# A change to a kernel

A Trainium2 kernel in raw Bass. Each change is traced through the code before it is run; then its result is given, and at the end why.

## The inputs

From the reference program:

~~~python
D_MODEL = 1024
BATCH = 1
SEQ = 256
DEPTH = 2
HEAD_DIM = 64
N_RET_HEADS = 8
N_MOBA_HEADS = 8
RET_WIDTH = N_RET_HEADS * HEAD_DIM
MOBA_WIDTH = N_MOBA_HEADS * HEAD_DIM
RET_CHUNK = 128
MOBA_BLOCK = 256
MOBA_TOPK = 3
MOBA_Q_BLOCK = 64
GMLP_CHUNK = 128
GMLP_GROUPS = 8
GMLP_WIDTH = 2 * D_MODEL
FFN_HIDDEN = 4 * D_MODEL
ROPE_THETA = 10000.0
LN_EPS = 1e-5
N_EVEN = (DEPTH + 1) // 2
N_ODD = DEPTH // 2
DEEPNORM_ALPHA = (2 * DEPTH) ** 0.25
DEEPNORM_BETA = (8 * DEPTH) ** -0.25
IN_COLS = 4 * RET_WIDTH + 3 * MOBA_WIDTH
IN_SPLITS = [RET_WIDTH * i for i in range(1, 5)] + [4 * RET_WIDTH + MOBA_WIDTH * i for i in range(1, 3)]
kernel_name = "retnet_moba_gmlp_deepnorm_hybrid"
_drawn_inputs = setup_inputs
def setup_inputs(seed: int = 0) -> dict:
    key = jax.random.key(seed)
    ks = jax.random.split(key, 18)
    f32 = jnp.float32
    nrm = lambda k, shape, scale: jax.random.normal(k, shape, f32) * scale
    x = jax.random.normal(ks[0], (BATCH, SEQ, D_MODEL), f32)
    offset = jax.random.randint(ks[1], (BATCH, 1), 0, 4096, dtype=jnp.int32)
    positions = offset + jnp.arange(SEQ, dtype=jnp.int32)[None, :]
    return {
        "x": x,
        "positions": positions,
        "ln_gain": 1.0 + nrm(ks[2], (DEPTH, 2, D_MODEL), 0.02),
        "ln_bias": nrm(ks[3], (DEPTH, 2, D_MODEL), 0.02),
        "mix_w_in": nrm(ks[4], (N_EVEN, D_MODEL, IN_COLS), D_MODEL ** -0.5),
        "ret_gn_gain": 1.0 + nrm(ks[5], (N_EVEN, RET_WIDTH), 0.02),
        "mix_w_out": nrm(ks[6], (N_EVEN, RET_WIDTH + MOBA_WIDTH, D_MODEL), (RET_WIDTH + MOBA_WIDTH) ** -0.5 * DEEPNORM_BETA),
        "gmlp_w_uv": nrm(ks[7], (N_ODD, D_MODEL, 2 * GMLP_WIDTH), D_MODEL ** -0.5),
        "gmlp_b_uv": nrm(ks[8], (N_ODD, 2 * GMLP_WIDTH), 0.02),
        "gmlp_ln_gain": 1.0 + nrm(ks[9], (N_ODD, GMLP_WIDTH), 0.02),
        "gmlp_ln_bias": nrm(ks[10], (N_ODD, GMLP_WIDTH), 0.02),
        "gmlp_w_s": nrm(ks[11], (N_ODD, GMLP_GROUPS, GMLP_CHUNK, GMLP_CHUNK), GMLP_CHUNK ** -0.5),
        "gmlp_b_s": 1.0 + nrm(ks[12], (N_ODD, GMLP_GROUPS, GMLP_CHUNK), 0.02),
        "gmlp_w_out": nrm(ks[13], (N_ODD, GMLP_WIDTH, D_MODEL), GMLP_WIDTH ** -0.5 * DEEPNORM_BETA),
        "ffn_w_in": nrm(ks[14], (DEPTH, D_MODEL, FFN_HIDDEN), D_MODEL ** -0.5),
        "ffn_w_out": nrm(ks[15], (DEPTH, FFN_HIDDEN, D_MODEL), FFN_HIDDEN ** -0.5 * DEEPNORM_BETA),
    }
def setup_inputs(seed=0):
    import zlib
    import numpy as np
    out = dict(_drawn_inputs(seed))
    spreads = {}
    factors = {'ret_gn_gain': 23.74,
     'gmlp_b_uv': 8.0,
     'gmlp_ln_gain': 43.006,
     'gmlp_ln_bias': 46.394,
     'gmlp_b_s': 31.0}
    for name, (base, spread) in spreads.items():
        noise = np.random.default_rng([zlib.crc32(name.encode()), seed]).standard_normal(out[name].shape)
        drawn = base * np.exp(spread * noise) if base else spread * noise
        out[name] = __import__('jax').numpy.asarray(drawn.astype(out[name].dtype))
    for name, factor in factors.items():
        out[name] = (out[name] * factor).astype(out[name].dtype)
    return out
~~~

## The kernel

This version passes the check below. Parts that the changes do not touch are left out, as marked.

~~~python
from contextlib import ExitStack
import numpy as np
import concourse.bass as bass
from concourse import mybir
F32 = mybir.dt.float32
F32R = mybir.dt.float32r
I32 = mybir.dt.int32
ALU = mybir.AluOpType
ACT = mybir.ActivationFunctionType
AX_X = mybir.AxisListType.X
P = 128
SEQ = 256
NT = SEQ // P
D = 1024
KD = D // P
HALF_D = D // 2
# ... lines 17 to 27 left out
ALPHA = float((2 * 2) ** 0.25)
QK_SCALE = float(HD) ** -0.5
MASKED = -3.0e38
LNS = 4
PIECES = 4
PW = D // PIECES
EVENTS = NT * PIECES
# ... lines 35 to 40 stand in the diff
HALF = UNIT // 2
SLOTS = 4
LOOK = 6
N_PROJ, N_OUT, N_FF, N_GV, N_GU, N_GO = 14, 4, 16, 8, 8, 8
U_PROJ = 0
U_OUT = U_PROJ + N_PROJ
U_FA = U_OUT + N_OUT
U_FB = U_FA + N_FF
U_GV = U_FB + N_FF
U_GU = U_GV + N_GV
# ... lines 51 to 54 left out
QB, KB, VB, QA, KA, VA, GA = range(7)
GROUP_COLUMN = [4 * RW, 5 * RW, 6 * RW, 0, RW, 2 * RW, 3 * RW]
ROTATED = (QB, KB, QA, KA)
def split_bits(value, bits, parts):
    out, rest = [], float(value)
    for n in range(parts):
        if n == parts - 1:
            out.append(float(np.float32(rest)))
# ... lines 63 to 70 left out
class Count:
    def __init__(self, eng, sem):
        self.eng, self.sem, self.n = eng, sem, 0
    def inc(self, ins):
        ins.then_inc(self.sem, 1)
        self.n += 1
        return self.n
    def wait(self, n=None):
        self.eng.wait_ge(self.sem, self.n if n is None else n)
def build(nc, x, positions, ln_gain, ln_bias, mix_w_in, ret_gn_gain, mix_w_out, gmlp_w_uv,
# ... lines 81 to 83 left out
    with ctx:
        def sb(name, shape, dt=F32):
            return ctx.enter_context(nc.sbuf_tensor(name, shape, dt))
        def sem(name):
            return ctx.enter_context(nc.semaphore(name))
# ... lines 89 to 91 left out
        xt_high = sb("xt_high", [P, KD, SEQ], F32R)
        xt_low = sb("xt_low", [P, KD, SEQ], F32R)
        ht_high = sb("ht_high", [P, 4, SEQ], F32R)
        ht_low = sb("ht_low", [P, 4, SEQ], F32R)
        resid = sb("resid", [P, NT, D])
        work = sb("work", [P, NT, D])
        ident = sb("ident", [P, P])
        ones = sb("ones", [P, P])
# ... lines 100 to 115 left out
        causal = area(15360, 3 * P)
# ... lines 117 to 133 left out
        vn_tile = work[:, 0, 0:512].rearrange("p (s t c) -> p s t c", s=2, t=NT)
        mixed = work[:, 0, 512:1024].rearrange("p (s c) -> p s c", s=2)
        u_tile = work[:, 1, :].rearrange("p (s c) -> p s c", s=4)
        used_cols = [0]
        def cols(n):
            a = used_cols[0]
            used_cols[0] += n
            return small[:, a:a + n]
        pos_f = cols(NT)
        mx = cols(2 * HEADS)
        neg_mx = cols(2 * HEADS)
        p_sum = cols(2 * HEADS)
        p_inv = cols(2 * HEADS)
# ... lines 147 to 153 stand in the diff
        v_mv = cols(2 * NT)
        v_rstd = cols(NT)
# ... lines 156 to 161 stand in the diff
        w_used = sem("w_used")
        x_landed = [sem(f"x_landed{q}") for q in range(PIECES)]
        rope_in_landed = sem("rope_in_landed")
        freq_landed = sem("freq_landed")
        decay_landed = sem("decay_landed")
# ... lines 167 to 176 left out
        ones_ready = sem("ones_ready")
        dve_step = sem("dve_step")
        half_pi_ready = sem("half_pi_ready")
# ... lines 180 to 184 left out
        xt_low_ready = sem("xt_low_ready")
# ... lines 186 to 202 left out
        gate_silu = sem("gate_silu")
# ... lines 204 to 210 left out
        y_done = sem("y_done")
# ... lines 212 to 237 left out
        w1_v = [ffn_w_in[l].rearrange("(k p) n -> p k n", p=P) for l in range(2)]
        w2_v = [ffn_w_out[l].rearrange("(k p) n -> p k n", p=P) for l in range(2)]
        def wide(tile, slot):
            return tile[:, slot, :].rearrange("p (k n) -> p k n", k=4)
        def tall(tile, slot, half):
# ... lines 243 to 251 stand in the diff
            act.wait_ge(raw_landed[half % (2 * SLOTS)], 16 * (u // SLOTS + 1 + i))
            if half >= 2 * SLOTS:
                act.wait_ge(w_used, half - 2 * SLOTS + 1 + 8 * i)
            nc.scalar.activation(flat(w_high, u % SLOTS, h), flat(raw, u % SLOTS, h),
                                 ACT.Copy).then_inc(w_high_ready, 1)
        def split_low(dve, unit_base, j, i=0):
            u, h = unit_base + j // 2, j % 2
            dve.wait_ge(w_high_ready, 2 * unit_base + j + 1 + 8 * i)
            nc.vector.tensor_tensor(flat(w_low, u % SLOTS, h), flat(raw, u % SLOTS, h),
                                    flat(w_high, u % SLOTS, h), ALU.subtract).then_inc(w_low_ready, 1)
        total_halves = 2 * UNITS
        def ahead(step, eng, unit_base, j, i=0):
            half = 2 * unit_base + j + LOOK
            if isinstance(i, int):
                half, i = half + 8 * i, 0
            if half < total_halves:
                step(eng, half // 2, half % 2, i)
        block = ctx.enter_context(nc.Block())
        @block.sync
        def _(sp):
            def load(half, i, src):
                if half >= 2 * SLOTS:
                    sp.wait_ge(w_low_ready, half - 2 * SLOTS + 1 + 8 * i)
# ... lines 275 to 277 left out
                sp.dma_start(dst, src).then_inc(raw_landed[half % (2 * SLOTS)], 16)
# ... lines 279 to 286 left out
            def load_tables(ln):
                if ln == 0:
                    sp.wait_ge(ret_decayed, HEADS)
                else:
                    sp.wait_ge(ln_done, EVENTS * ln)
# ... lines 292 to 295 left out
            for j in range(2 * N_PROJ):
                if j < PIECES:
                    s = slice(j * PW, (j + 1) * PW)
                    sp.dma_start(resid[:, :, s], x_v[:, :, s]).then_inc(x_landed[j], 16)
# ... lines 300 to 326 left out
            with sp.Fori(0, N_GV // 4) as i:
                for j in range(8):
                    c = GW + (2 * i + j // 4) * RW
                    load(2 * U_GV + j, i, w_uv_v[:, 2 * (j % 4):2 * (j % 4) + 2, bass.ds(c, RW)])
# ... lines 331 to 336 left out
            for t in range(NT):
                for n in range(2):
                    sp.wait_ge(ln_done, EVENTS * (LNS - 1) + OUT_ORDER.index((t, 2 * n + 1)) + 1)
                    s = slice(n * HALF_D, (n + 1) * HALF_D)
                    sp.dma_start(out_v[:, t, s], resid[:, t, s]).then_inc(out_written[2 * t + n], 16)
            for s in out_written:
                sp.wait_ge(s, 16)
# ... lines 344 to 357 stand in the diff
                .then_inc(consts_ready, 1)
            lower = causal[:, P:3 * P]
            nc.gpsimd.affine_select(out=lower, in_=lower, compare_op=ALU.is_ge, fill=MASKED, base=0,
                                    pattern=[[0, 2], [-1, P]], channel_multiplier=1) \
                .then_inc(consts_ready, 1)
            def angle_part(n):
                w = NT * ROPE_HALF
                return work[:, 0, n * w:(n + 1) * w].rearrange("p (t f) -> p t f", t=NT)
            def angles():
                pool.wait_ge(rope_in_landed, 16)
                step.inc(nc.gpsimd.tensor_copy(pos_f, pos_i[:, :]))
                pool.wait_ge(freq_landed, 16)
                step.wait()
                for t in range(NT):
                    step.inc(nc.gpsimd.tensor_scalar(ang[:, t, :], freq[:, :], pos_f[:, t:t + 1], None, ALU.mult))
                step.wait()
                magic = 1.5 * 2.0 ** 23
                for level, parts in ((24, 6), (12, 5), (0, 4)):
                    period = 2.0 * np.pi * 2.0 ** level
                    step.inc(nc.gpsimd.tensor_scalar(turns[:, :, :], ang[:, :, :], float(1.0 / period), magic,
                                                     ALU.mult, ALU.add))
                    step.wait()
                    step.inc(nc.gpsimd.tensor_scalar(turns[:, :, :], turns[:, :, :], magic, None, ALU.subtract))
# ... lines 381 to 392 left out
            for r in range(len(ROTATED)):
                for t in range(NT):
# ... lines 395 to 397 left out
                    nc.gpsimd.tensor_tensor(qk_n[r % 2][:, t, :], work[:, t, 0:RW],
                                            work[:, t, RW:2 * RW], ALU.add).then_inc(rope_added, 1)
            pool.wait_ge(gain_landed, 16)
            for t in range(NT):
                pool.wait_ge(gate_silu, t + 1)
# ... lines 403 to 423 left out
        @block.scalar
        def _(act):
            def ln_scalar(ln, t):
                act.wait_ge(ln_var, NT * ln + t + 1)
                nc.scalar.activation(ln_rstd[:, t:t + 1], ln_rstd[:, t:t + 1], ACT.Sqrt) \
                    .then_inc(ln_std, 1)
# ... lines 430 to 436 stand in the diff
                    act.wait_ge(qk_turned, NT * ROTATED.index(g) + t + 1)
                    nc.scalar.activation(qk_t[g][:, :, t * P:(t + 1) * P],
                                         ps_m[:, 2 * (g % 2) + t, :].rearrange("p (k c) -> p k c", k=4),
                                         ACT.Copy).then_inc(qk_t_ready, 1)
            def v_out(g):
                act.wait_ge(w_used, 4 * (g + 1))
                for t in range(NT):
                    nc.scalar.activation(v_n[g][:, t, :], ps_m[:, 2 * (g % 2) + t, :],
                                         ACT.Copy).then_inc(v_ready, 1)
            def exps(batch):
                act.wait_ge(moba_max, batch + 1)
                for h in range(4 * batch, 4 * batch + 4):
                    for t, s in ((1, slice(0, 2 * P)), (0, slice(2 * P, 3 * P))):
                        c = t * HEADS + h
                        nc.scalar.activation(p_moba[:, h, s], p_moba[:, h, s], ACT.Exp,
                                             bias=neg_mx[:, c:c + 1], scale=QK_SCALE,
                                             accum_out=p_sum[:, c:c + 1]).then_inc(moba_exp, 1)
            def p_out(h):
                act.wait_ge(p_turned, h + 1)
                nc.scalar.activation(p_moba[:, h, :], ps_y[:, h % 4, 0:3 * P], ACT.Copy) \
# ... lines 457 to 462 left out
            for j in range(2 * N_PROJ):
                ahead(split_high, act, 0, j)
                if j == 1:
                    act.wait_ge(angles_ready, 1)
                    act.wait_ge(half_pi_ready, 1)
# ... lines 468 to 473 left out
                    for s in (slice(0, ROPE_HALF), slice(ROPE_HALF, HD)):
                        nc.scalar.activation(cos2[:, :, s], turns[:, :, :], ACT.Sin, bias=half_pi,
                                             scale=-1.0).then_inc(rope_tab_ready, 1)
# ... lines 477 to 487 left out
                if j == 22:
                    for t in range(NT):
                        act.wait_ge(c_turned, t + 1)
                        nc.scalar.activation(ht_high[:, :, t * P:(t + 1) * P],
                                             ps_y[:, t, :].rearrange("p (k c) -> p k c", k=4), ACT.Copy) \
# ... lines 493 to 497 left out
            act.wait_ge(w_used, 4 * (GA + 1))
            for t in range(NT):
                nc.scalar.activation(gate[:, t, :], ps_m[:, 2 * (GA % 2) + t, :], ACT.Silu) \
                    .then_inc(gate_silu, 1)
            for j in range(2):
                ahead(split_high, act, U_OUT, j)
            for t in range(NT):
                act.wait_ge(c_turned, NT + t + 1)
                nc.scalar.activation(xt_high[:, 0:4, t * P:(t + 1) * P],
                                     ps_m[:, 2 + t, :].rearrange("p (k c) -> p k c", k=4), ACT.Copy) \
                    .then_inc(c_high_ready, 1)
            for j in range(2, 4):
                ahead(split_high, act, U_OUT, j)
            def tail(ln, unit_base):
                ahead(split_high, act, unit_base, 0)
                ln_scalar(ln, 0)
                if ln == LNS - 1:
# ... lines 515 to 523 stand in the diff
            def tall_stage(unit_base, n, tile_base, finish, ready, after_first=None):
                def tile(i, j):
                    ahead(split_high, act, unit_base, j, i)
                    if isinstance(i, int) and 8 * i + j == 2 * n - 1:
                        for k in range(2):
                            hidden_high(k, ready, 2 * (unit_base + n))
                    act.wait_ge(w_used, 2 * unit_base + 8 * i + j + 1)
                    finish(i, j, ps_m[:, j % 4, 0:SEQ]).then_inc(act_out, 1)
                bodies = n // 4
                first = 0
                if after_first is not None:
# ... lines 535 to 537 left out
                    first = 1
                with act.Fori(first, bodies - 1) as i:
# ... lines 540 to 543 left out
            def relu_tile(i, j, bank):
                return nc.scalar.activation(hidden[:, bass.ds(8 * i + j, 1), :].rearrange("p a b -> p (a b)"),
                                            bank, ACT.Relu)
            def hidden_high(n, ready, half, i=0):
                act.wait_ge(hidden_ready, ready + n + 1 + 8 * i)
                act.wait_ge(w_used, half + n - 4 + 1 + 8 * i)
# ... lines 550 to 565 left out
            def small_tables():
                act.wait_ge(ws_turned, 3)
                nc.scalar.activation(cols48[:, :], ps_y[:, 2, 0:3 * GM], ACT.Copy).then_inc(ws_t_ready, 1)
# ... lines 569 to 584 left out
            for j in range(2 * N_GU):
                ahead(split_high, act, U_GU, j)
# ... lines 587 to 589 left out
                act.wait_ge(w_used, 2 * U_GU + j + 1)
                if j >= 4:
                    act.wait_ge(hidden_ready, FM + j - 3)
                nc.scalar.activation(u_tile[:, j % 4, :], ps_m[:, j % 4, 0:SEQ], ACT.Gelu_apprx_tanh,
                                     bias=cols48[:, j:j + 1]).then_inc(act_out, 1)
            rows_stage(2, U_GO, GM, FM)
            tall_stage(U_FC, N_FF, FM + GM, relu_tile, FM + GM)
            rows_stage(3, U_FD, FM, FM + GM)
        @block.vector
        def _(dve):
            step = Count(dve, dve_step)
            def xt_piece(turned, e, order):
# ... lines 602 to 629 stand in the diff
                t, q = order[e]
                s = slice(q * PW, (q + 1) * PW)
                return step.inc(nc.vector.scalar_tensor_tensor(
                    out=work[:, t, s], in0=work[:, t, s], scalar=ln_mv[:, 2 * t:2 * t + 1],
                    in1=ln_tab[:, 0, s], op0=ALU.subtract, op1=ALU.mult))
            def scale(ln, e, order, centred):
                t, q = order[e]
                s = slice(q * PW, (q + 1) * PW)
                dve.wait_ge(ln_std, NT * ln + t + 1)
                step.wait(centred)
                nc.vector.scalar_tensor_tensor(out=resid[:, t, s], in0=work[:, t, s],
# ... lines 641 to 674 stand in the diff
                        xt_piece(0, NT * q + t, IN_ORDER)
                split_low(dve, 0, j)
            def rope(g):
                dve.wait_ge(w_used, 4 * (g + 1))
                r = ROTATED.index(g)
                if r == 0:
                    dve.wait_ge(rope_tab_ready, 4)
                for t in range(NT):
                    if r > 0:
                        dve.wait_ge(rope_added, NT * (r - 1) + t + 1)
                    src = ps_m[:, 2 * (g % 2) + t, :].rearrange("p (h d) -> p h d", h=HEADS)
                    a = work[:, t, 0:RW].rearrange("p (h d) -> p h d", h=HEADS)
                    b = work[:, t, RW:2 * RW].rearrange("p (h d) -> p h d", h=HEADS)
                    wide_cos = cos2[:, t:t + 1, :].to_broadcast([P, HEADS, HD])
                    wide_sin = sin2[:, t:t + 1, :].to_broadcast([P, HEADS, HD])
                    nc.vector.tensor_tensor(a, src, wide_cos, ALU.mult).then_inc(rope_products, 1)
                    for to, of in ((slice(0, ROPE_HALF), slice(ROPE_HALF, HD)),
                                   (slice(ROPE_HALF, HD), slice(0, ROPE_HALF))):
                        nc.vector.tensor_tensor(b[:, :, to], src[:, :, of], wide_sin[:, :, to],
                                                ALU.mult).then_inc(rope_products, 1)
# ... lines 695 to 731 left out
            def group_statistics():
                dve.wait_ge(ret_out, 1)
                for t in range(NT):
                    for h in range(HEADS):
                        c = 6 * (t * HEADS + h)
                        step.inc(nc.vector.bn_stats(gn_stats[:, c:c + 6], ps_m[:, 2 + t, h * HD:(h + 1) * HD]))
                step.wait()
                for c in range(2 * HEADS):
                    step.inc(nc.vector.bn_aggr(gn_mv[:, 2 * c:2 * c + 2], gn_stats[:, 6 * c:6 * c + 6]))
                step.wait()
                rstd_of(gn_pairs[:, :, 1], gn_rstd).then_inc(gn_var, 1)
            def group_norm():
                for t in range(NT):
                    y = y_ret[:, t, :].rearrange("p (h d) -> p h d", h=HEADS)
                    s = slice(t * HEADS, (t + 1) * HEADS)
                    step.inc(nc.vector.tensor_tensor(y, ps_m[:, 2 + t, :].rearrange("p (h d) -> p h d", h=HEADS),
                                                     per_head(gn_pairs[:, s, 0]), ALU.subtract))
                dve.wait_ge(gn_std, 1)
                step.wait()
                for t in range(NT):
                    y = y_ret[:, t, :].rearrange("p (h d) -> p h d", h=HEADS)
# ... lines 753 to 764 stand in the diff
                    moba_mask(1)
                if j == 20:
                    moba_output()
                if j == 22:
                    for t in range(NT):
                        dve.wait_ge(c_high_ready, t + 1)
                        nc.vector.tensor_tensor(ht_low[:, :, t * P:(t + 1) * P],
                                                ps_y[:, t, :].rearrange("p (k c) -> p k c", k=4),
                                                ht_high[:, :, t * P:(t + 1) * P], ALU.subtract) \
# ... lines 774 to 785 left out
            for j in range(2):
                ahead(split_low, dve, U_OUT, j)
            for t in range(NT):
                dve.wait_ge(c_high_ready, NT + t + 1)
                nc.vector.tensor_tensor(xt_low[:, 0:4, t * P:(t + 1) * P],
                                        ps_m[:, 2 + t, :].rearrange("p (k c) -> p k c", k=4),
                                        xt_high[:, 0:4, t * P:(t + 1) * P], ALU.subtract) \
                    .then_inc(c_low_ready, 1)
            for j in range(2, 4):
                ahead(split_low, dve, U_OUT, j)
            def tail(ln, unit_base):
                ahead(split_low, dve, unit_base, 0)
                layer_norm(ln, 2 * unit_base + 4)
                for j in range(1, 4):
                    ahead(split_low, dve, unit_base, j)
            tail(0, U_OUT + 2)
            def tall_stage(unit_base, n):
                with dve.Fori(0, n // 4) as i:
                    for j in range(8):
                        ahead(split_low, dve, unit_base, j, i)
            def hidden_low(n, seen, i=0):
                dve.wait_ge(ht_high_ready, seen + n + 1 + 8 * i)
                src = hidden[:, n, :] if isinstance(i, int) and i == 0 else \
                    hidden[:, bass.ds(8 * i + n, 1), :].rearrange("p a b -> p (a b)")
                nc.vector.tensor_tensor(ht_low[:, n % 4, :], src, ht_high[:, n % 4, :], ALU.subtract) \
                    .then_inc(ht_low_ready, 1)
            def rows_stage(ln, unit_base, tiles, seen, between=None):
# ... lines 813 to 815 left out
                if loops > 1:
                    with dve.Fori(0, loops) as i:
                        for j in range(8):
                            ahead(split_low, dve, unit_base, j, i)
                            hidden_low(j + 2, seen, i)
                if between is not None:
                    between()
                for n in range(8 * loops if loops > 1 else 0, tiles - 4):
                    ahead(split_low, dve, unit_base, n)
# ... lines 825 to 828 left out
            def spatial_table():
# ... lines 830 to 832 left out
                for m in range(GM):
                    g = m // 2
                    bank = 3 if g < 4 else 0
# ... lines 836 to 843 left out
            with dve.Fori(0, N_GV // 4) as i:
                for j in range(8):
                    ahead(split_low, dve, U_GV, j, i)
                    if j % 4 == 3:
                        g = j // 4
                        dve.wait_ge(w_used, 2 * U_GV + 8 * i + j + 1)
# ... lines 850 to 863 left out
            def normalise(m):
                for t in range(NT):
                    nc.vector.tensor_scalar(vn_tile[:, m % 2, t, :], v_gate[:, t, m * P:(m + 1) * P],
                                            v_mv[:, 2 * t:2 * t + 1], v_rstd[:, t:t + 1],
                                            ALU.subtract, ALU.mult).then_inc(vn_ready, 1)
            def mix(m):
                dve.wait_ge(hidden_ready, FM - 1 + m)
                nc.vector.scalar_tensor_tensor(
                    out=mixed[:, m % 2, :].rearrange("p (t c) -> p t c", t=NT),
                    in0=ps_y[:, m % 4, 0:SEQ].rearrange("p (t c) -> p t c", t=NT),
# ... lines 874 to 879 left out
            for m in range(GM):
                ahead(split_low, dve, U_GU, m)
# ... lines 882 to 888 left out
        @block.tensor
        def _(pe):
            def turn(bank, src, n=4):
                for c in range(n):
                    last = nc.tensor.transpose(bank[:, c * P:(c + 1) * P], src[:, c * P:(c + 1) * P], ident[:, :])
# ... lines 894 to 917 stand in the diff
                for t in range(NT):
                    turn_piece(0, NT * q + t, IN_ORDER)
            pe.wait_ge(consts_ready, 1)
            turn_input(0)
            turn_input(1)
            def turn_qk(g):
                r = ROTATED.index(g)
                for t in range(NT):
                    pe.wait_ge(rope_added, NT * r + t + 1)
                    turn(ps_m[:, 2 * (g % 2) + t, :], qk_n[r % 2][:, t, :]).then_inc(qk_turned, 1)
            def scores_moba(pair):
                for h in (2 * pair, 2 * pair + 1):
                    rows = slice((h % 2) * HD, (h % 2 + 1) * HD)
                    if h >= 4:
                        pe.wait_ge(moba_masked, h - 3)
                    q, k = qk_t[QB][rows, pair, :], qk_t[KB][rows, pair, :]
                    bank = ps_y[:, h % 4, :]
                    nc.tensor.matmul(bank[:, 0:2 * P], q[:, P:2 * P], k[:, 0:2 * P], start=True, stop=True)
                    nc.tensor.matmul(bank[:, 2 * P:3 * P], q[:, 0:P], k[:, 0:P], start=True, stop=True) \
                        .then_inc(moba_scores, 1)
            def scores_ret(pair):
                for h in (2 * pair, 2 * pair + 1):
# ... lines 940 to 943 left out
                    bank = ps_y[:, h % 4, :]
# ... lines 945 to 947 left out
            def turn_p(h):
# ... lines 949 to 953 left out
                turn(ps_y[:, h % 4, :], p_moba[:, h, :], 3).then_inc(p_turned, 1)
            def values_moba():
                pe.wait_ge(v_ready, NT)
                pe.wait_ge(p_t_ready, HEADS)
                for h in range(HEADS):
# ... lines 959 to 962 left out
                    mm = nc.tensor.matmul(ps_y[:, 2, c], w[:, 2 * P:3 * P], v_n[VB][:, 0, c],
                                          start=True, stop=True)
                mm.then_inc(moba_out, 1)
            def values_ret():
                pe.wait_ge(v_ready, 2 * NT)
                for h in range(HEADS):
# ... lines 969 to 973 left out
                    mm = nc.tensor.matmul(ps_m[:, 3, c], w[:, 2 * P:3 * P], v_n[VA][:, 1, c],
                                          start=False, stop=True)
                mm.then_inc(ret_out, 1)
            def turn_moba_output():
                for t in range(NT):
                    pe.wait_ge(y_moba_ready, t + 1)
                    turn(ps_y[:, t, :], y_moba[:, t, :]).then_inc(c_turned, 1)
            pair_read = {VB: (qk_t_ready, NT), QA: (qk_t_ready, 2 * NT), KA: (v_ready, NT),
                         VA: (qk_t_ready, 3 * NT), GA: (qk_t_ready, 4 * NT)}
            for j in range(2 * N_PROJ):
# ... lines 984 to 986 left out
                if g == 0:
                    if q in (1, 2):
                        turn_input(q + 1)
                    pe.wait_ge(xt_low_ready, pieces_in(IN_ORDER, q))
                pe.wait_ge(w_low_ready, j + 1)
                wide_half((j // 2) % SLOTS, q, [ps_m[:, 2 * (g % 2) + t, :] for t in range(NT)]) \
                    .then_inc(w_used, 1)
                if j in (5, 9, 17, 21):
                    turn_qk((QB, KB, None, QA, KA)[(j - 5) // 4])
# ... lines 996 to 1011 left out
                    pe.wait_ge(c_low_ready, NT)
                    scores_ret(0)
                    scores_ret(1)
                if j == 24:
                    scores_ret(2)
# ... lines 1017 to 1053 stand in the diff
                if j == 1:
                    for t in range(NT):
                        pe.wait_ge(y_ret_ready, t + 1)
                        turn(ps_m[:, 2 + t, :], y_ret[:, t, :]).then_inc(c_turned, 1)
            pe.wait_ge(c_low_ready, 2 * NT)
            rows_tail(0, U_OUT + 2, lambda j: (xt_high[:, j, :], xt_low[:, j, :]), lambda j: None)
            def tall_products(slot, half, bank, ks=range(KD)):
                hi, lo = tall(w_high, slot, half), tall(w_low, slot, half)
                for k in ks:
                    nc.tensor.matmul(bank, hi[:, k, :], xt_high[:, k, :], start=(k == 0), stop=False)
                    nc.tensor.matmul(bank, hi[:, k, :], xt_low[:, k, :], start=False, stop=False)
                    mm = nc.tensor.matmul(bank, lo[:, k, :], xt_high[:, k, :], start=False, stop=(k == KD - 1))
                return mm
            def tall_stage(unit_base, n, tile_base, ln, after_first=None):
                def tile(i, j):
                    pe.wait_ge(w_low_ready, 2 * unit_base + 8 * i + j + 1)
                    if not (isinstance(i, int) and tile_base + 8 * i + j < 4):
                        pe.wait_ge(act_out, tile_base + 8 * i + j - 3)
                    tall_products((unit_base + j // 2) % SLOTS, j % 2, ps_m[:, j % 4, 0:SEQ]) \
                        .then_inc(w_used, 1)
# ... lines 1074 to 1076 left out
                pe.wait_ge(w_low_ready, 2 * unit_base + 3)
                for q in range(PIECES):
                    pe.wait_ge(xt_low_ready, EVENTS * (ln + 1) + pieces_in(LN_ORDER, q))
                    for j in range(3):
                        mm = tall_products((unit_base + j // 2) % SLOTS, j % 2, ps_m[:, j, 0:SEQ],
                                           (2 * q, 2 * q + 1))
                        if q == PIECES - 1:
                            mm.then_inc(w_used, 1)
# ... lines 1085 to 1093 left out
            def rows_stage(ln, unit_base, tiles, seen, between=None):
                def ready(j, i=0):
                    pe.wait_ge(ht_low_ready, seen + j + 1 + 8 * i)
                for j in range(4):
                    pe.wait_ge(w_low_ready, 2 * unit_base + j + 1)
# ... lines 1099 to 1103 left out
                if loops > 1:
                    with pe.Fori(0, loops) as i:
                        for j in range(4, 12):
                            pe.wait_ge(w_low_ready, 2 * unit_base + 8 * i + j + 1)
                            ready(j, i)
                            rows_half(unit_base, j, (ht_high[:, j % 4, :], ht_low[:, j % 4, :]), False)
                for j in range(4 + (8 * loops if loops > 1 else 0), tiles - 4):
                    pe.wait_ge(w_low_ready, 2 * unit_base + j + 1)
                    ready(j)
                    rows_half(unit_base, j, (ht_high[:, j % 4, :], ht_low[:, j % 4, :]), False)
                if between is not None:
                    pe.wait_ge(spatial_add_ready, GM)
                rows_tail(ln, unit_base + tiles // 2 - 2, lambda j: (ht_high[:, j, :], ht_low[:, j, :]),
                          lambda j: ready(tiles - 4 + j))
            def row_sum_products():
                pe.wait_ge(ones_ready, 1)
                pe.wait_ge(ws_t_ready, 3)
                for b, bank in ((0, 3), (1, 0)):
                    nc.tensor.matmul(ps_m[:, bank, :], ones[:, :],
                                     ws_t[:, 4 * b:4 * b + 4, :].rearrange("p g c -> p (g c)"),
                                     start=True, stop=True).then_inc(row_sums, 1)
            def turn_small():
                pe.wait_ge(ws_masked, 1)
                for b in range(2):
                    turn(ps_y[:, b, :], ws_n[:, 4 * b:4 * b + 4, :].rearrange("p g c -> p (g c)")) \
                        .then_inc(ws_turned, 1)
                for s in rows_landed:
                    pe.wait_ge(s, 16)
                nc.tensor.transpose(ps_y[:, 2, 0:3 * GM], rows48[:, :], ident[0:3 * GM, 0:3 * GM]) \
                    .then_inc(ws_turned, 1)
            tall_stage(U_FA, N_FF, 0, 0, turn_small)
# ... lines 1135 to 1149 stand in the diff
                wide_half((U_GV + j // 2) % SLOTS, q, [ps_m[:, 2 * (g % 2) + t, :] for t in range(NT)]) \
                    .then_inc(w_used, 1)
            def mix_tile(m):
                pe.wait_ge(vn_ready, 2 * m + 2)
                if m >= 4:
                    pe.wait_ge(mixed_ready, m - 3)
                for t in range(NT):
                    mm = nc.tensor.matmul(ps_y[:, m % 4, t * P:(t + 1) * P], vn_tile[:, m % 2, t, :],
                                          ws_t[:, m // 2, :], start=True, stop=True)
                mm.then_inc(spatial_done, 1)
            mixed_after = {m: (m - 2,) for m in range(2, 10)}
            mixed_after.update({10: (8, 9), 11: (10,), 12: (11, 12), 13: (13,), 14: (14, 15)})
            for m in range(GM):
                pe.wait_ge(w_low_ready, 2 * U_GU + m + 1)
# ... lines 1164 to 1167 left out
                tall_products((U_GU + m // 2) % SLOTS, m % 2, ps_m[:, m % 4, 0:SEQ]) \
                    .then_inc(w_used, 1)
                for n in mixed_after.get(m, ()):
# ... lines 1171 to 1196 left out
~~~

## The check

Each version is built for the chip and then run in the instruction-level simulator with its race detector on. The run must end, and the outputs must be finite and agree with the reference within bounds. A version can fail by a data race, a semaphore race, a deadlock, NaN or inf, wrong values, a read of memory that it has not written, or a refusal by the build. The simulator fills memory that was never written with NaN and refuses most reads of bytes that still belong to an earlier tile.

## Change 1, to the kernel above

~~~diff
--- before.py
+++ after.py
@@ -35,6 +35,9 @@
 IN_ORDER = [(t, q) for q in range(PIECES) for t in range(NT)]
 LN_ORDER = [(0, 0), (0, 1), (1, 0), (1, 1), (0, 2), (1, 2), (0, 3), (1, 3)]
 OUT_ORDER = [(t, q) for t in range(NT) for q in range(PIECES)]
+LN_ORDERS = [LN_ORDER, OUT_ORDER, LN_ORDER, OUT_ORDER]
+Y_BLOCKS = [(0, 0, 512), (0, 512, 512), (1, 0, 512), (1, 512, 256), (1, 768, 256)]
+LAST_BLOCK = len(Y_BLOCKS) - 1
 def pieces_in(order, q):
     return 1 + max(order.index((t, p)) for t in range(NT) for p in range(q + 1))
 UNIT = 2048
@@ -147,7 +150,7 @@
         gn_stats = cols(6 * 2 * HEADS)
         gn_mv = cols(2 * 2 * HEADS)
         gn_rstd = cols(2 * HEADS)
-        ln_stats = cols(6 * 2 * NT)
+        ln_stats = cols(6 * 4 * NT)
         ln_mv = cols(2 * NT)
         ln_rstd = cols(NT)
         v_stats = cols(6 * 4 * NT)
@@ -156,6 +159,8 @@
         half_pi = cols(1)
         ps_y = ctx.enter_context(nc.psum_tensor("ps_y", [P, 4, 512], F32))
         ps_m = ctx.enter_context(nc.psum_tensor("ps_m", [P, 4, 512], F32))
+        def y_bank(b):
+            return ps_m[:, 1, 0:Y_BLOCKS[b][2]] if b == LAST_BLOCK else ps_y[:, b, 0:Y_BLOCKS[b][2]]
         raw_landed = [sem(f"raw_landed{i}") for i in range(2 * SLOTS)]
         w_high_ready = sem("w_high_ready")
         w_low_ready = sem("w_low_ready")
@@ -243,9 +248,15 @@
             return tile[:, slot, half * HALF:(half + 1) * HALF].rearrange("p (k c) -> p k c", k=KD)
         def flat(tile, slot, half):
             return tile[:, slot, half * HALF:(half + 1) * HALF]
-        TURN_BANKS = [ps_m[:, 3, 0:PW]] + [ps_y[:, b, 0:PW] for b in range(4)]
-        def piece_bank(e):
-            return TURN_BANKS[e % len(TURN_BANKS)].rearrange("p (k c) -> p k c", k=2)
+        TURNS = 5
+        def piece_bank(order, e):
+            banks = ((ps_m, 3), (ps_y, 0), (ps_y, 1), (ps_y, 2), (ps_y, 3))
+            if order is OUT_ORDER:
+                banks = ((ps_m, 3), (ps_y, 0), (ps_y, 1), (ps_m, 2), (ps_y, 2))
+            tile, bank = banks[e % TURNS]
+            return tile[:, bank, 0:PW]
+        def piece_tiles(order, e):
+            return piece_bank(order, e).rearrange("p (k c) -> p k c", k=2)
         def split_high(act, unit_base, j, i=0):
             u, h = unit_base + j // 2, j % 2
             half = 2 * unit_base + j
@@ -344,14 +355,14 @@
         @block.gpsimd
         def _(pool):
             step = Count(pool, pool_step)
+            step.inc(nc.gpsimd.memset(ident[:, :], 0.0))
+            step.inc(nc.gpsimd.memset(causal, 0.0))
+            nc.gpsimd.memset(ones[:, :], 1.0).then_inc(ones_ready, 1)
+            nc.gpsimd.memset(half_pi, float(np.pi / 2)).then_inc(half_pi_ready, 1)
             pool.dma_start(pos_i[:, :], positions.rearrange("a (t p) -> p (a t)", p=P),
                            allow_slow_non_contiguous=True) \
                 .then_inc(rope_in_landed, 16)
             pool.dma_start(freq[:, :], inv_freq.partition_broadcast(P)).then_inc(freq_landed, 16)
-            step.inc(nc.gpsimd.memset(ident[:, :], 0.0))
-            step.inc(nc.gpsimd.memset(causal, 0.0))
-            nc.gpsimd.memset(ones[:, :], 1.0).then_inc(ones_ready, 1)
-            nc.gpsimd.memset(half_pi, float(np.pi / 2)).then_inc(half_pi_ready, 1)
             step.wait()
             nc.gpsimd.affine_select(out=ident[:, :], in_=ident[:, :], compare_op=ALU.not_equal,
                                     fill=1.0, base=0, pattern=[[-1, P]], channel_multiplier=1) \
@@ -430,7 +441,7 @@
             def xt_piece(turned, e, order):
                 t, q = order[e]
                 act.wait_ge(xt_turned, turned + e + 1)
-                nc.scalar.activation(xt_high[:, 2 * q:2 * q + 2, t * P:(t + 1) * P], piece_bank(e),
+                nc.scalar.activation(xt_high[:, 2 * q:2 * q + 2, t * P:(t + 1) * P], piece_tiles(order, e),
                                      ACT.Copy).then_inc(xt_high_ready, 1)
             def qk_out(g):
                 for t in range(NT):
@@ -515,9 +526,9 @@
                     ln_scalar(ln, 1)
                     return
                 for e in range(EVENTS):
-                    if LN_ORDER[e] == (1, 0):
+                    if LN_ORDERS[ln][e] == (1, 0):
                         ln_scalar(ln, 1)
-                    xt_piece(EVENTS * (ln + 1), e, LN_ORDER)
+                    xt_piece(EVENTS * (ln + 1), e, LN_ORDERS[ln])
                 for j in range(1, 4):
                     ahead(split_high, act, unit_base, j)
             tail(0, U_OUT + 2)
@@ -602,28 +613,30 @@
                 t, q = order[e]
                 dve.wait_ge(xt_high_ready, turned + e + 1)
                 s = (slice(None), slice(2 * q, 2 * q + 2), slice(t * P, (t + 1) * P))
-                nc.vector.tensor_tensor(xt_low[s], piece_bank(e), xt_high[s], ALU.subtract) \
+                nc.vector.tensor_tensor(xt_low[s], piece_tiles(order, e), xt_high[s], ALU.subtract) \
                     .then_inc(xt_low_ready, 1)
             def rstd_of(var, out_cols):
                 step.inc(nc.vector.tensor_scalar(out_cols, var, EPS, None, ALU.add))
                 step.wait()
                 return nc.vector.reciprocal(out_cols, out_cols)
-            def add_resid(ln, t, n, end):
-                if (t, n) == (1, 1):
+            def add_resid(ln, block, end):
+                if block == LAST_BLOCK:
                     dve.wait_ge(w_used, end)
                 else:
-                    dve.wait_ge(y_done, 3 * ln + 2 * t + n + 1)
-                s = slice(n * HALF_D, (n + 1) * HALF_D)
+                    dve.wait_ge(y_done, LAST_BLOCK * ln + block + 1)
+                t, start, width = Y_BLOCKS[block]
+                s = slice(start, start + width)
                 step.inc(nc.vector.scalar_tensor_tensor(
-                    out=work[:, t, s], in0=resid[:, t, s], scalar=ALPHA, in1=ps_y[:, 2 * t + n, :],
+                    out=work[:, t, s], in0=resid[:, t, s], scalar=ALPHA, in1=y_bank(block),
                     op0=ALU.mult, op1=ALU.add))
                 step.wait()
-                c = 6 * (2 * t + n)
-                step.inc(nc.vector.bn_stats(ln_stats[:, c:c + 6], work[:, t, s]))
+                for q in range(start // PW, (start + width) // PW):
+                    c = 6 * (4 * t + q)
+                    step.inc(nc.vector.bn_stats(ln_stats[:, c:c + 6], work[:, t, q * PW:(q + 1) * PW]))
             def variance(ln, t):
                 step.wait()
                 mv = ln_mv[:, 2 * t:2 * t + 2]
-                step.inc(nc.vector.bn_aggr(mv, ln_stats[:, 12 * t:12 * t + 12]))
+                step.inc(nc.vector.bn_aggr(mv, ln_stats[:, 24 * t:24 * t + 24]))
                 step.wait()
                 rstd_of(mv[:, 1:2], ln_rstd[:, t:t + 1]).then_inc(ln_var, 1)
             def centre(e, order):
@@ -641,34 +654,35 @@
                                                scalar=ln_rstd[:, t:t + 1], in1=ln_tab[:, 1, s],
                                                op0=ALU.mult, op1=ALU.add).then_inc(ln_done, 1)
             def layer_norm(ln, end):
-                last = ln == LNS - 1
-                order = OUT_ORDER if last else LN_ORDER
-                for n in range(2):
-                    add_resid(ln, 0, n, end)
+                order = LN_ORDERS[ln]
+                first = order.index((1, 0))
+                lows = [0]
+                def low_parts(upto):
+                    while lows[0] <= upto and ln < LNS - 1:
+                        xt_piece(EVENTS * (ln + 1), lows[0], order)
+                        lows[0] += 1
+                for block in (0, 1):
+                    add_resid(ln, block, end)
                 variance(ln, 0)
                 dve.wait_ge(tab_landed, 16 * (ln + 1))
                 dve.wait_ge(tab2_landed, 16 * (ln + 1))
-                first = order.index((1, 0))
                 centred = [centre(0, order)]
                 for e in range(first):
                     if e + 1 < first:
                         centred.append(centre(e + 1, order))
                     scale(ln, e, order, centred[e])
-                add_resid(ln, 1, 0, end)
-                if not last:
-                    xt_piece(EVENTS * (ln + 1), 0, order)
-                add_resid(ln, 1, 1, end)
+                add_resid(ln, 2, end)
+                low_parts(first // 2 - 1)
+                add_resid(ln, 3, end)
+                add_resid(ln, 4, end)
                 variance(ln, 1)
                 centred.append(centre(first, order))
                 for e in range(first, EVENTS):
-                    if e > first and not last:
-                        xt_piece(EVENTS * (ln + 1), e - 2, order)
+                    scale(ln, e, order, centred[e])
                     if e + 1 < EVENTS:
                         centred.append(centre(e + 1, order))
-                    scale(ln, e, order, centred[e])
-                if not last:
-                    for e in range(EVENTS - 2, EVENTS):
-                        xt_piece(EVENTS * (ln + 1), e, order)
+                    low_parts(e - 1)
+                low_parts(EVENTS - 1)
             for j, q in ((0, 0), (1, 1), (2, None), (3, 2), (4, 3), (5, None)):
                 if q is not None:
                     for t in range(NT):
@@ -753,12 +767,11 @@
                     step.inc(nc.vector.tensor_tensor(y, y, per_head(gn_rstd[:, t * HEADS:(t + 1) * HEADS]),
                                                      ALU.mult))
                 step.wait()
+            rope_at = {2: QB, 8: KB, 16: QA, 20: KA}
             for j in range(2 * N_PROJ):
-                if j == 2:
-                    rope(QB)
+                if j in rope_at:
+                    rope(rope_at[j])
                 ahead(split_low, dve, 0, j)
-                if j in (8, 16, 20):
-                    rope(j // 4 - 1)
                 if j == 12:
                     moba_mask(0)
                 if j == 14:
@@ -894,24 +907,26 @@
                 return last
             def turn_piece(turned, e, order):
                 t, q = order[e]
-                if e >= len(TURN_BANKS):
-                    pe.wait_ge(xt_low_ready, turned + e - len(TURN_BANKS) + 1)
-                turn(TURN_BANKS[e % len(TURN_BANKS)], resid[:, t, q * PW:(q + 1) * PW], 2) \
+                if e >= TURNS:
+                    pe.wait_ge(xt_low_ready, turned + e - TURNS + 1)
+                turn(piece_bank(order, e), resid[:, t, q * PW:(q + 1) * PW], 2) \
                     .then_inc(xt_turned, 1)
             def turn_ln(ln, e):
                 pe.wait_ge(ln_done, EVENTS * ln + e + 1)
-                turn_piece(EVENTS * (ln + 1), e, LN_ORDER)
-            def wide_half(slot, quarter, banks):
+                turn_piece(EVENTS * (ln + 1), e, LN_ORDERS[ln])
+            def wide_products(slot, quarter, t, bank):
                 hi, lo = wide(w_high, slot), wide(w_low, slot)
+                s = slice(t * P, (t + 1) * P)
                 for k in (2 * quarter, 2 * quarter + 1):
                     k4 = k % 4
-                    for t in range(NT):
-                        s = slice(t * P, (t + 1) * P)
-                        out_b = banks[t]
-                        nc.tensor.matmul(out_b, xt_high[:, k, s], hi[:, k4, :], start=(k == 0), stop=False)
-                        nc.tensor.matmul(out_b, xt_high[:, k, s], lo[:, k4, :], start=False, stop=False)
-                        mm = nc.tensor.matmul(out_b, xt_low[:, k, s], hi[:, k4, :], start=False,
-                                              stop=(k == KD - 1))
+                    nc.tensor.matmul(bank, xt_high[:, k, s], hi[:, k4, :], start=(k == 0), stop=False)
+                    nc.tensor.matmul(bank, xt_high[:, k, s], lo[:, k4, :], start=False, stop=False)
+                    mm = nc.tensor.matmul(bank, xt_low[:, k, s], hi[:, k4, :], start=False,
+                                          stop=(k == KD - 1))
+                return mm
+            def wide_half(slot, quarter, banks):
+                for t in range(NT):
+                    mm = wide_products(slot, quarter, t, banks[t])
                 return mm
             def turn_input(q):
                 pe.wait_ge(x_landed[q], 16)
@@ -1017,37 +1032,37 @@
                     scores_ret(3)
                 if j == 25:
                     values_ret()
-            def rows_products(stationary, t, n, slot, half, start, stop):
+            def rows_products(stationary, block, slot, half, start, stop):
                 (hi, lo) = stationary
+                t, first_col, width = Y_BLOCKS[block]
                 s = slice(t * P, (t + 1) * P)
-                c = slice(n * HALF_D, (n + 1) * HALF_D)
-                bank = ps_y[:, 2 * t + n, :]
+                c = slice(first_col, first_col + width)
+                bank = y_bank(block)
                 wh, wl = flat(w_high, slot, half)[:, c], flat(w_low, slot, half)[:, c]
                 nc.tensor.matmul(bank, hi[:, s], wh, start=start, stop=False)
                 nc.tensor.matmul(bank, hi[:, s], wl, start=False, stop=False)
                 return nc.tensor.matmul(bank, lo[:, s], wh, start=False, stop=stop)
             def rows_half(unit_base, j, stationary, start):
-                for t in range(NT):
-                    for n in range(2):
-                        mm = rows_products(stationary, t, n, (unit_base + j // 2) % SLOTS, j % 2, start, False)
+                for block in range(len(Y_BLOCKS)):
+                    mm = rows_products(stationary, block, (unit_base + j // 2) % SLOTS, j % 2, start, False)
                 mm.then_inc(w_used, 1)
             def rows_tail(ln, unit_base, stationary, ready):
-                for t in range(NT):
-                    for n in range(2):
-                        for j in range(4):
-                            if t == 0 and n == 0:
-                                pe.wait_ge(w_low_ready, 2 * unit_base + j + 1)
-                                ready(j)
-                            mm = rows_products(stationary(j), t, n, (unit_base + j // 2) % SLOTS, j % 2,
-                                               False, j == 3)
-                            if (t, n) == (1, 1):
-                                mm.then_inc(w_used, 1)
-                                if j == 1 and ln < LNS - 1:
-                                    turn_ln(ln, 0)
-                                    turn_ln(ln, 1)
-                        if (t, n) != (1, 1):
-                            mm.then_inc(y_done, 1)
+                for block in range(len(Y_BLOCKS)):
+                    for j in range(4):
+                        if block == 0:
+                            pe.wait_ge(w_low_ready, 2 * unit_base + j + 1)
+                            ready(j)
+                        mm = rows_products(stationary(j), block, (unit_base + j // 2) % SLOTS, j % 2,
+                                           False, j == 3)
+                        if block == LAST_BLOCK:
+                            mm.then_inc(w_used, 1)
+                    if block < LAST_BLOCK:
+                        mm.then_inc(y_done, 1)
+                    if block == LAST_BLOCK - 1 and ln < LNS - 1:
+                        turn_ln(ln, 0)
+                        turn_ln(ln, 1)
             pe.wait_ge(ret_decayed, HEADS)
+            pe.wait_ge(gate_silu, NT)
             for j in range(4):
                 pe.wait_ge(w_low_ready, 2 * U_OUT + j + 1)
                 rows_half(U_OUT, j, (ht_high[:, j, :], ht_low[:, j, :]), j == 0)
@@ -1135,15 +1150,20 @@
             pe.wait_ge(act_out, FM)
             pe.wait_ge(ws_t_ready, 3)
             rows_stage(1, U_FB, FM, 0, row_sum_products)
-            for e in (2, 3):
-                turn_ln(1, e)
-            for j in range(2 * N_GV):
+            turn_ln(1, 2)
+            turn_ln(1, 3)
+            for t in range(NT):
+                for q in range(4):
+                    if t == 0:
+                        pe.wait_ge(w_low_ready, 2 * U_GV + q + 1)
+                    pe.wait_ge(xt_low_ready, 2 * EVENTS + 4 * t + q + 1)
+                    mm = wide_products((U_GV + q // 2) % SLOTS, q, t, ps_m[:, t, :])
+                    if t == 1:
+                        mm.then_inc(w_used, 1)
+                    for e in {(0, 2): (4,), (0, 3): (5, 6), (1, 0): (7,)}.get((t, q), ()):
+                        turn_ln(1, e)
+            for j in range(4, 2 * N_GV):
                 g, q = j // 4, j % 4
-                if g == 0:
-                    if q in (1, 2):
-                        turn_ln(1, 2 + 2 * q)
-                        turn_ln(1, 3 + 2 * q)
-                    pe.wait_ge(xt_low_ready, 2 * EVENTS + pieces_in(LN_ORDER, q))
                 if q == 0 and g >= 2:
                     pe.wait_ge(v_biased, NT * (g - 1))
                 pe.wait_ge(w_low_ready, 2 * U_GV + j + 1)
~~~

### Trace

1. Hunks in order.
 - Constants: `LN_ORDERS` (ln 1 now uses `OUT_ORDER`), five `Y_BLOCKS`, `LAST_BLOCK` = 4.
 - `ln_stats` grows by 24 fp32 columns of `small`.
 - `y_bank(b)`: block 4 moves to `ps_m` bank 1, blocks 0 to 3 stay in `ps_y`.
 - `piece_bank`: transpose banks now depend on the order.
 - GpSimd: four memsets move ahead of two DMAs.
 - ScalarE: `piece_tiles`, and `LN_ORDERS[ln]` in `tail`.
 - VectorE: `add_resid` by block, 256-wide `bn_stats`, a rewritten `layer_norm`, `rope_at`.
 - TensorE: `turn_piece`, `wide_products`, `rows_products`, `rows_tail`, a `gate_silu` wait, and a new first group for the GV stage.

2. Statistics. Block 0 covers q = 0, 1 of t = 0. Block 3 covers q = 2 of t = 1, and block 4 covers q = 3. The columns `6 * (4 * t + q)` run to 48, and `24 * t:24 * t + 24` reads exactly the four records of one t. All records have 256 elements. The width of `small` is in lines left out, so its room is not judged.

3. GpSimd. `step.wait()` still follows the memsets of `ident` and `causal`, and no DMA reads them. The two DMAs only issue a little later. Nothing is lost.

4. Rope moves. `rope(KB)` at j = 8 waits for `w_used` 8, that is TensorE halves 0 to 7. VectorE has already issued `ahead` for j up to 7, which covers halves up to 13, so the wait can be met. j = 16 and 20 wait for 16 and 20 in the same way.

5. Is `ps_m` bank 1 free when block 4 first writes it? At `U_OUT`, GA = 6 occupied banks 0 and 1, read by the `Silu`. The new `pe.wait_ge(gate_silu, NT)` closes that. Before the FB rows, `pe.wait_ge(act_out, FM)` stands. For the FD rows, ScalarE issues `hidden_high(0, ...)` only at tile 31, after the relu of tile 29 in its strict FIFO, and `ready(0)` depends on it through VectorE. For the GO rows, mix 15 waits for `hidden_ready` FM + 14, which covers tile 13, the last in bank 1. The TensorE wait before those rows is in lines left out.

6. Do accumulation groups share a bank? The PSUM page of the Trainium skill says a first matmul clears bits over its whole bank and quadrants. Each of the five blocks has its own bank (`ps_y` 0 to 3, `ps_m` 1), so the start flags at j = 0 do not meet. A 256-column output fits one bank.

7. Tail of ln 0, with `LN_ORDER`. After block 3, TensorE waits for `ln_done` 1 and 2. VectorE produces these after blocks 0 and 1, with `ln_scalar(0)` from ScalarE. They turn into `ps_m` 3 and `ps_y` 0, and block 0 has been consumed by then. VectorE's `low_parts(0)` needs turn 0, which has been issued after block 3. `y_done` counts four per norm: `LAST_BLOCK * ln + block + 1` agrees. Block 4 then raises `w_used` four times. The stage proceeds.

8. Tail of ln 1, with `OUT_ORDER`. Banks by event: e0 `ps_m` 3, e1 `ps_y` 0, e2 `ps_y` 1, e3 `ps_m` 2, e4 `ps_y` 2, e5 `ps_m` 3, e6 `ps_y` 0, e7 `ps_y` 1. e5 to e7 wait for `xt_low_ready` of e0 to e2. GV group 1 at j = 4 takes `ps_m` 2 and 3 after the (1, 3) product has waited for all eight lows. The bank reuse is ordered.

9. Which weight halves are ready when the new GV group begins? `ahead` adds `LOOK` = 6. In the VectorE `rows_stage`, `for n in range(..., tiles - 4)` ends at n = 27 for 32 tiles, which is half 2·U_FB + 33 = 2·U_GV + 1. The tail takes a base two units before the next stage, as in `tail(0, U_OUT + 2)` and `rows_tail(ln, unit_base + tiles // 2 - 2, ...)`. So `ahead(split_low, dve, unit_base, 0)` gives half 2(U_GV − 2) + 6 = 2·U_GV + 2. Only after the whole of `layer_norm` does `for j in range(1, 4)` give 2·U_GV + 3, 4, 5. ScalarE does the same: j = 1 to 3 come after its eight `xt_piece` calls. `tall_stage` agrees with this limit, as it waits only for `2 * unit_base + 3` before its pieces. The call of the tail for ln 1 lies in lines left out, but later loops restart at `ahead(split_low, dve, U_GV, 0, i)`, half 2·U_GV + 6, so the sequence without gaps is fixed.

10. First trips of the new TensorE group, t = 0.
 - q = 0: `w_low_ready` 2·U_GV + 1 (half +0), `xt_low_ready` 17. Both met.
 - q = 1: half +1 and low of e1. Met.
 - q = 2: half +2, ready from the tail's j = 0. Low of e2 comes in `low_parts(3)` after `scale` of e = 4, which needs `ln_scalar(1)`. ScalarE reaches that after e3, and turns 2 and 3 were issued before the group. Met. Then `turn_ln(1, 4)` needs `ln_done` 13, from that same scale. Met.
 - q = 3: `pe.wait_ge(w_low_ready, 2 * U_GV + q + 1)` is 2·U_GV + 4, so half +3 must have been split by VectorE.

11. Can half +3 be split at that point? VectorE splits it after `layer_norm(1)` returns. That ends with `low_parts(EVENTS - 1)`, whose `xt_piece` of e = 7 waits for `xt_high_ready`. ScalarE makes that piece after `act.wait_ge(xt_turned, turned + e + 1)` for e = 7. TensorE issues turns 5 and 6 after the (0, 3) product and turn 7 after (1, 0). All of them are behind the wait for half +3 on the same in-order stream.
 VectorE in fact stops earlier. At e = 6 of its loop, after `scale(6)`, `low_parts(5)` needs piece 5, whose transpose TensorE has not issued. ScalarE stops at `xt_piece` for e = 5, before its own `ahead(split_high, ..., 1)` for half +3. Each of the three engines waits on another.

12. Does another increment satisfy the wait? `w_low_ready` is raised only by `split_low`, one per half, in order, so the count stays at 2·U_GV + 3. The removed loop shows the difference: it issued turns 4 to 7 at q = 1 and q = 2, ahead of the wait for half +3, so the norm could finish. The new placement `{(0, 2): (4,), (0, 3): (5, 6), (1, 0): (7,)}` puts turn 5 behind the wait. No timing breaks the cycle.

13. Weighing. The bank moves, statistics, counts and ln 0 tail close on printed lines, apart from the unseen room in `small` and the unseen wait before the GO rows. The cycle in steps 10 to 12 holds on every schedule, and it is met at the first group of the GV stage, before the GO rows. The forecast is a hang: TensorE at `w_low_ready` 2·U_GV + 4, ScalarE at `xt_turned` for piece 5, VectorE at `xt_high_ready` for piece 5.

Verdict before the run: it deadlocks (chance of passing: 4 in 100).

### Result

The version deadlocked.

~~~text
DeadlockException: Deadlock detected!
simulate(): machine quiescent with 9 timeline(s) still parked — deadlock:
  Core 0: DVE waits for ACT, ACT waits for PE, PE waits for DVE.
  The program has branches, so an instruction said to be still to come may never run.
  Core 0: DVE is stuck at I-3182 (TensorTensor, kernel.py:616): xt_high_ready (Sem140) is 21 and must be >= 22. ACT I-1854 (Activation, kernel.py:444) would add 1, but ACT is stuck at it; 10 more instructions would add to it.
  Core 0: ACT is stuck at I-1854 (Activation, kernel.py:444): xt_turned (Sem139) is 21 and must be >= 22. PE I-5468 (Matmult, kernel.py:906) would add 1, but comes 9 instructions after I-5458, where PE is stuck; 10 more instructions would add to it.
  Core 0: PE is stuck at I-5458 (EventSemaphore, just before kernel.py:922): w_low_ready (Sem109) is 103 and must be >= 104. DVE I-3191 (TensorTensor, kernel.py:271) would add 1, but comes 5 instructions after I-3182, where DVE is stuck; 60 more instructions would add to it.
  Core 0: SP is stuck at I-7244 (FusedRegOps, just before kernel.py:289): w_low_ready (Sem109) is 103 and must be >= 104. DVE I-3191 (TensorTensor, kernel.py:271) would add 1, but comes 5 instructions after I-3182, where DVE is stuck; 60 more instructions would add to it.
  Core 0: PL is stuck at
~~~

## Trying a fix

Steps 10 and 11 found it. PE at kernel.py:922 needs `w_low_ready` 104, half 103, 2·U_GV + 3. DVE is stuck at 616 on `xt_high_ready` 22, ACT at 444 on `xt_turned` 22, both before splitting it. Splitting half 103 before the norm keeps the new turn order.

~~~diff
--- before.py
+++ after.py
@@ -37,4 +37,5 @@
 OUT_ORDER = [(t, q) for t in range(NT) for q in range(PIECES)]
 LN_ORDERS = [LN_ORDER, OUT_ORDER, LN_ORDER, OUT_ORDER]
+EARLY_HALVES = [1, 2, 1, 1]
 Y_BLOCKS = [(0, 0, 512), (0, 512, 512), (1, 0, 512), (1, 512, 256), (1, 768, 256)]
 LAST_BLOCK = len(Y_BLOCKS) - 1
@@ -521,5 +522,6 @@
                 ahead(split_high, act, U_OUT, j)
             def tail(ln, unit_base):
-                ahead(split_high, act, unit_base, 0)
+                for j in range(EARLY_HALVES[ln]):
+                    ahead(split_high, act, unit_base, j)
                 ln_scalar(ln, 0)
                 if ln == LNS - 1:
@@ -530,5 +532,5 @@
                         ln_scalar(ln, 1)
                     xt_piece(EVENTS * (ln + 1), e, LN_ORDERS[ln])
-                for j in range(1, 4):
+                for j in range(EARLY_HALVES[ln], 4):
                     ahead(split_high, act, unit_base, j)
             tail(0, U_OUT + 2)
@@ -808,7 +810,8 @@
                 ahead(split_low, dve, U_OUT, j)
             def tail(ln, unit_base):
-                ahead(split_low, dve, unit_base, 0)
+                for j in range(EARLY_HALVES[ln]):
+                    ahead(split_low, dve, unit_base, j)
                 layer_norm(ln, 2 * unit_base + 4)
-                for j in range(1, 4):
+                for j in range(EARLY_HALVES[ln], 4):
                     ahead(split_low, dve, unit_base, j)
             tail(0, U_OUT + 2)
~~~

Half 103 waits for `w_used` 96, raised before `rows_tail`, and SP is already past its load, since it is stuck on a later one. PE can then finish (0, 3) and issue turns 5 to 7. Counts and slots are unchanged, and the other norms keep their order. The remaining risk is a fault behind the deadlock, chiefly block 4 in `ps_m` bank 1 before the GO rows, where the guarding wait is left out. The cure itself looks firm. Chance of passing: 85 in 100.

The patched version passed the check.

The pass confirms that the cycle is gone and that no second fault lay behind it in the simulator; the patched version was not run on a chip. The patch cures the fault and keeps TensorE's new order. For ln 1 both engines now take the split of half 103 ahead of the norm's work. The forecast's "guarding wait" before the GO rows is a guess at left-out lines. By the printed lines, placing turns 5 to 7 before the wait for half 103 would be another mend (not run), but it would take back part of the new turn order.

## Why change 1 failed

A wait can be met only if the instruction that raises it does not itself depend on work behind that wait in the same in-order stream. The late split also stood in the earlier passing kernel, where the removed loop's turns at q = 1 and q = 2 protected it. The Trainium skill's debugging page names unsatisfiable semaphore waits as a cause of hangs, so a chip would hang too (not run).

The trace in hindsight. The forecast was right. Steps 9 to 12 decided it, and they hold. Step 9 rested on the tail call for ln 1, which is left out; the result settles it. Step 5 leaned on unprinted lines for the first FD rows and the GO rows. The passing patched version settles those for the simulator only, along with the room in `small`.

To carry over. When work that other engines wait for, such as these transposes, is moved later in one engine's stream, list every wait now ahead of it, and check that the increments each wait needs can be raised without that work.
